# Reworking the per-bit decision of the top-256 threshold search, shifting the DVE/ACT counting split, and removing dead code

A Trainium2 kernel in raw Bass, reviewed for correctness before it was run.

## The reference

~~~python
import math
import jax
import jax.numpy as jnp
from jax import lax
import numpy as np
D_MODEL = 1024
BATCH = 1
SEQ = 4096
DEPTH = 1
DEC_BATCH = 8
DEC_SEQ = 16
PAST_LEN = 1024
CHUNK = 64
HEAD_DIM = 64
H_A = 8
KVH_A = 2
G_A = H_A // KVH_A
WINDOW = 128
WIN_CHUNKS = WINDOW // CHUNK
H_B = 8
KVH_B = 2
G_B = H_B // KVH_B
H_IDX = 4
D_IDX = 64
TOPK_MAX = 256
Q_BLOCK = 128
N_BUCKETS = 32
MAX_DIST = 128
H_TOT = H_A + H_B
D_A = H_A * HEAD_DIM
D_B = H_B * HEAD_DIM
D_MIX = D_A + D_B
EPS = 1e-6
SPLIT_SIZES = (D_A, KVH_A * HEAD_DIM, KVH_A * HEAD_DIM, D_A,
               D_B, KVH_B * HEAD_DIM, KVH_B * HEAD_DIM, D_B,
               H_IDX * D_IDX, D_IDX, H_IDX)
N_IN = sum(SPLIT_SIZES)
SPLIT_POINTS = tuple(int(c) for c in np.cumsum(SPLIT_SIZES)[:-1])
kernel_name = 'hybrid_stream_swa_sink_dsa_step'
def rms_norm(x, g):
    xf = x.astype(jnp.float32)
    y = xf * lax.rsqrt(jnp.mean(xf * xf, axis=-1, keepdims=True) + EPS)
    return (y * g.astype(jnp.float32)).astype(x.dtype)
def rel_bucket(rel):
    nb = N_BUCKETS // 2
    max_exact = nb // 2
    side = jnp.where(rel > 0, nb, 0)
    n = jnp.abs(rel)
    nf = jnp.maximum(n, 1).astype(jnp.float32)
    large = max_exact + (jnp.log(nf / max_exact) / math.log(MAX_DIST / max_exact)
                         * (nb - max_exact)).astype(jnp.int32)
    large = jnp.minimum(large, nb - 1)
    return side + jnp.where(n < max_exact, n, large)
def project(x, norm_g, w_in, qn_a, kn_a, qn_b, kn_b):
    b, t, _ = x.shape
    h = rms_norm(x, norm_g)
    p = h @ w_in
    qa, ka, va, ga, qb, kb, vb, gb, qi, ki, wi = jnp.split(p, SPLIT_POINTS, axis=-1)
    qa = rms_norm(qa.reshape(b, t, KVH_A, G_A, HEAD_DIM), qn_a)
    ka = rms_norm(ka.reshape(b, t, KVH_A, HEAD_DIM), kn_a)
    va = va.reshape(b, t, KVH_A, HEAD_DIM)
    qb = rms_norm(qb.reshape(b, t, KVH_B, G_B, HEAD_DIM), qn_b)
    kb = rms_norm(kb.reshape(b, t, KVH_B, HEAD_DIM), kn_b)
    vb = vb.reshape(b, t, KVH_B, HEAD_DIM)
    qi = qi.reshape(b, t, H_IDX, D_IDX)
    return qa, ka, va, ga, qb, kb, vb, gb, qi, ki, wi
def sink_attention(q, k, v, bias, mask, sink):
    s = jnp.einsum('...qhgd,...khd->...hgqk', q, k).astype(jnp.float32) * (HEAD_DIM ** -0.5)
    s = s + bias.astype(jnp.float32).transpose(2, 0, 1).reshape(KVH_A, G_A, bias.shape[0], bias.shape[1])
    s = jnp.where(mask, s, -jnp.inf)
    sk = sink.astype(jnp.float32).reshape(KVH_A, G_A, 1, 1)
    m = jnp.maximum(jnp.max(s, axis=-1, keepdims=True), sk)
    p = jnp.exp(s - m)
    w = p / (jnp.sum(p, axis=-1, keepdims=True) + jnp.exp(sk - m))
    return jnp.einsum('...hgqk,...khd->...qhgd', w.astype(v.dtype), v)
def swa_prompt(q, k, v, sink, rel_bias):
    b, t = q.shape[:2]
    n_c = t // CHUNK
    pad = WIN_CHUNKS * CHUNK
    band = pad + CHUNK
    kc = jnp.pad(k, ((0, 0), (pad, 0), (0, 0), (0, 0))).reshape(b, n_c + WIN_CHUNKS, CHUNK, KVH_A, HEAD_DIM)
    vc = jnp.pad(v, ((0, 0), (pad, 0), (0, 0), (0, 0))).reshape(b, n_c + WIN_CHUNKS, CHUNK, KVH_A, HEAD_DIM)
    kband = jnp.concatenate([kc[:, j:j + n_c] for j in range(WIN_CHUNKS + 1)], axis=2)
    vband = jnp.concatenate([vc[:, j:j + n_c] for j in range(WIN_CHUNKS + 1)], axis=2)
    qc = q.reshape(b, n_c, CHUNK, KVH_A, G_A, HEAD_DIM)
    rel = jnp.arange(band)[None, :] - pad - jnp.arange(CHUNK)[:, None]
    bias = rel_bias[rel_bucket(rel)][..., :H_A]
    key_pos = jnp.arange(n_c)[:, None] * CHUNK + jnp.arange(band)[None, :] - pad
    mask = (key_pos >= 0)[None, :, None, None, None, :]
    o = sink_attention(qc, kband, vband, bias, mask, sink)
    w_keep = min(WINDOW, t)
    return o.reshape(b, t, D_A), k[:, t - w_keep:], v[:, t - w_keep:]
def swa_step(q, k, v, ck, cv, sink, rel_bias):
    b, ds = q.shape[:2]
    w = ck.shape[1]
    kk = jnp.concatenate([ck, k], axis=1)
    vv = jnp.concatenate([cv, v], axis=1)
    rel = jnp.arange(w + ds)[None, :] - w - jnp.arange(ds)[:, None]
    bias = rel_bias[rel_bucket(rel)][..., :H_A]
    o = sink_attention(q, kk, vv, bias, True, sink)
    return o.reshape(b, ds, D_A), kk[:, ds:], vv[:, ds:]
def dsa_attend(q, qi, wi, k_all, v_all, ki_all, t_pos, topk, rel_bias):
    bsz, l_keys = k_all.shape[:2]
    q_chunk = t_pos // CHUNK
    adm = (jnp.arange(l_keys) // CHUNK)[None, None, :] <= q_chunk[None, :, None]
    r = jax.nn.relu(jnp.einsum('bqhe,ble->bqhl', qi, ki_all).astype(jnp.float32))
    score = jnp.einsum('bqhl,bqh->bql', r, wi.astype(jnp.float32))
    score = jnp.where(adm, score, -jnp.inf)
    _, idx = lax.top_k(score, topk)
    valid = (idx // CHUNK) <= q_chunk[None, :, None]
    bi = jnp.arange(bsz)[:, None, None]
    kg = k_all[bi, idx]
    vg = v_all[bi, idx]
    s = jnp.einsum('bqhgd,bqkhd->bqhgk', q, kg).astype(jnp.float32) * (HEAD_DIM ** -0.5)
    bias = rel_bias[rel_bucket(idx - t_pos[None, :, None])][..., H_A:].astype(jnp.float32)
    bias = bias.reshape(idx.shape[0], idx.shape[1], idx.shape[2], KVH_B, G_B).transpose(0, 1, 3, 4, 2)
    s = jnp.where(valid[:, :, None, None, :], s + bias, -jnp.inf)
    w = jax.nn.softmax(s, axis=-1)
    return jnp.einsum('bqhgk,bqkhd->bqhgd', w.astype(v_all.dtype), vg)
def dsa_prompt(q, k, v, qi, ki, wi, rel_bias):
    b, t = q.shape[:2]
    topk = min(TOPK_MAX, t // 4)
    n_qb = t // Q_BLOCK
    def to_blocks(a):
        return jnp.moveaxis(a.reshape((b, n_qb, Q_BLOCK) + a.shape[2:]), 1, 0)
    def block(args):
        qb, qib, wib, t0 = args
        t_pos = t0 + jnp.arange(Q_BLOCK)
        return dsa_attend(qb, qib, wib, k, v, ki, t_pos, topk, rel_bias)
    o = lax.map(block, (to_blocks(q), to_blocks(qi), to_blocks(wi), jnp.arange(n_qb) * Q_BLOCK))
    return jnp.moveaxis(o, 0, 1).reshape(b, t, D_B)
def dsa_step(q, k, v, qi, ki, wi, ck, cv, cki, rel_bias):
    b, ds = q.shape[:2]
    past = ck.shape[1]
    kk = jnp.concatenate([ck, k], axis=1)
    vv = jnp.concatenate([cv, v], axis=1)
    kki = jnp.concatenate([cki, ki], axis=1)
    topk = min(TOPK_MAX, (past + ds) // 4)
    t_pos = past + jnp.arange(ds)
    o = dsa_attend(q, qi, wi, kk, vv, kki, t_pos, topk, rel_bias)
    return o.reshape(b, ds, D_B)
def merge(oa, ga, ob, gb, w_out):
    y = jnp.concatenate([oa * jax.nn.silu(ga), ob * jax.nn.silu(gb)], axis=-1)
    return y @ w_out
def setup_inputs(seed: int = 0) -> dict:
    key = jax.random.key(seed)
    ks = jax.random.split(key, 16)
    f = jnp.float32
    w_win = min(WINDOW, PAST_LEN)
    return {
        'x_prompt': jax.random.normal(ks[0], (BATCH, SEQ, D_MODEL), f),
        'x_sample': jax.random.normal(ks[1], (DEC_BATCH, DEC_SEQ, D_MODEL), f),
        'cache_a_k': jax.random.normal(ks[2], (DEPTH, DEC_BATCH, w_win, KVH_A, HEAD_DIM), f),
        'cache_a_v': jax.random.normal(ks[3], (DEPTH, DEC_BATCH, w_win, KVH_A, HEAD_DIM), f),
        'cache_b_k': jax.random.normal(ks[4], (DEPTH, DEC_BATCH, PAST_LEN, KVH_B, HEAD_DIM), f),
        'cache_b_v': jax.random.normal(ks[5], (DEPTH, DEC_BATCH, PAST_LEN, KVH_B, HEAD_DIM), f),
        'cache_b_kidx': jax.random.normal(ks[6], (DEPTH, DEC_BATCH, PAST_LEN, D_IDX), f),
        'norm_g': 1.0 + 0.02 * jax.random.normal(ks[7], (DEPTH, D_MODEL), f),
        'w_in': jax.random.normal(ks[8], (DEPTH, D_MODEL, N_IN), f) * D_MODEL ** -0.5,
        'q_norm_a': 1.0 + 0.02 * jax.random.normal(ks[9], (DEPTH, HEAD_DIM), f),
        'k_norm_a': 1.0 + 0.02 * jax.random.normal(ks[10], (DEPTH, HEAD_DIM), f),
        'q_norm_b': 1.0 + 0.02 * jax.random.normal(ks[11], (DEPTH, HEAD_DIM), f),
        'k_norm_b': 1.0 + 0.02 * jax.random.normal(ks[12], (DEPTH, HEAD_DIM), f),
        'sink_a': 0.5 * jax.random.normal(ks[13], (DEPTH, H_A), f),
        'rel_bias': 0.5 * jax.random.normal(ks[14], (N_BUCKETS, H_TOT), f),
        'w_out': jax.random.normal(ks[15], (DEPTH, D_MIX, D_MODEL), f) * D_MIX ** -0.5,
    }
def reference(x_prompt, x_sample, cache_a_k, cache_a_v, cache_b_k, cache_b_v, cache_b_kidx,
              norm_g, w_in, q_norm_a, k_norm_a, q_norm_b, k_norm_b, sink_a, rel_bias, w_out):
    xp, xs = x_prompt, x_sample
    pa_k, pa_v, pb_k, pb_v, pb_ki = [], [], [], [], []
    sa_k, sa_v, sb_k, sb_v, sb_ki = [], [], [], [], []
    for l in range(DEPTH):
        lw = (norm_g[l], w_in[l], q_norm_a[l], k_norm_a[l], q_norm_b[l], k_norm_b[l])
        qa, ka, va, ga, qb, kb, vb, gb, qi, ki, wi = project(xp, *lw)
        oa, ka_keep, va_keep = swa_prompt(qa, ka, va, sink_a[l], rel_bias)
        ob = dsa_prompt(qb, kb, vb, qi, ki, wi, rel_bias)
        xp = xp + merge(oa, ga, ob, gb, w_out[l])
        pa_k.append(ka_keep)
        pa_v.append(va_keep)
        pb_k.append(kb)
        pb_v.append(vb)
        pb_ki.append(ki)
        qa, ka, va, ga, qb, kb, vb, gb, qi, ki, wi = project(xs, *lw)
        oa, ka_buf, va_buf = swa_step(qa, ka, va, cache_a_k[l], cache_a_v[l], sink_a[l], rel_bias)
        ob = dsa_step(qb, kb, vb, qi, ki, wi, cache_b_k[l], cache_b_v[l], cache_b_kidx[l], rel_bias)
        xs = xs + merge(oa, ga, ob, gb, w_out[l])
        sa_k.append(ka_buf)
        sa_v.append(va_buf)
        sb_k.append(kb)
        sb_v.append(vb)
        sb_ki.append(ki)
    return (xp, xs,
            jnp.stack(pa_k), jnp.stack(pa_v), jnp.stack(pb_k), jnp.stack(pb_v), jnp.stack(pb_ki),
            jnp.stack(sa_k), jnp.stack(sa_v), jnp.stack(sb_k), jnp.stack(sb_v), jnp.stack(sb_ki))
_drawn_inputs = setup_inputs
def setup_inputs(seed=0):
    import zlib
    import numpy as np
    out = dict(_drawn_inputs(seed))
    spreads = {}
    factors = {'norm_g': 2.834, 'q_norm_a': 8.0, 'q_norm_b': 8.0, 'k_norm_b': 3.133, 'sink_a': 64.0}
    for name, (base, spread) in spreads.items():
        noise = np.random.default_rng([zlib.crc32(name.encode()), seed]).standard_normal(out[name].shape)
        drawn = base * np.exp(spread * noise) if base else spread * noise
        out[name] = jnp.asarray(drawn.astype(out[name].dtype))
    for name, factor in factors.items():
        out[name] = (out[name] * factor).astype(out[name].dtype)
    return out
~~~

## The kernel before

This version passed the check below.

Parts that the change does not touch are left out, as marked.

~~~python
from contextlib import ExitStack
import numpy as np
import concourse.bass as bass
from concourse import mybir
F32 = mybir.dt.float32
BF16 = mybir.dt.bfloat16
I32 = mybir.dt.int32
ALU = mybir.AluOpType
ACT = mybir.ActivationFunctionType
AX = mybir.AxisListType
P = 128
D_MODEL = 1024
KC = D_MODEL // P
SEQ = 4096
BATCHES = 8
DEC = 16
PAST = 1024
CHUNK = 64
HD = 64
HEADS = 8
KVH = 2
GROUP = HEADS // KVH
IDX_HEADS = 4
WINDOW = 128
TOPK = 256
BUCKETS = 32
EPS = 1e-6
N_IN = 2884
TILES = SEQ // P
SAMPLE = TILES
STEP = 512
NEAR = 2 * P
NEG = -1e30
PAD = -3e38
FAR_MAX = SEQ
WIDE = FAR_MAX + NEAR
T_COLS = 10 * P
RAMP = 384
QA, KA, VA, GA = 0, 512, 640, 768
QB, KB, VB, GB = 1280, 1792, 1920, 2048
QI, KI, WI = 2560, 2816, 2880
HALF = 768
PQI, PKI, PWI = 1536, 1792, 1856
CLASSES = [(2 + 4 * c, min(6 + 4 * c, TILES), c + 1) for c in range(8)]
# ... lines 45 to 62 left out
def build(nc, x_prompt, x_sample, cache_a_k, cache_a_v, cache_b_k, cache_b_v, cache_b_kidx,
# ... lines 64 to 67 left out
    def scratch(name, shape, dt=F32):
        return nc.dram_tensor(name, shape, dt, kind="Internal").ap()
# ... lines 70 to 86 left out
def stage_one(nc, x_prompt, x_sample, norm_g, w_in, q_norm_a, k_norm_a, q_norm_b, k_norm_b,
# ... lines 88 to 90 left out
    with ExitStack() as ctx:
        def sb(name, shape, dt=F32):
            return ctx.enter_context(nc.sbuf_tensor(name, shape, dt))
        def sem(name):
            return ctx.enter_context(nc.semaphore(name))
# ... lines 96 to 103 left out
        qk = sb("qk", [P, 2 * 10 * HD])
        qkT = sb("qkT", [P, T_COLS])
        qiT = sb("qiT", [HD, IDX_HEADS * P])
        kiT = sb("kiT", [HD, P + SEQ + P])
        small = sb("small", [P, 64])
        score = sb("score", [P, WIDE])
        relu = sb("relu", [P, 2, STEP])
        pad = sb("pad", [P, 2 * STEP], BF16)
        picks = sb("picks", [P, WIDE], BF16)
        ties = sb("ties", [P, WIDE], BF16)
        bits = sb("bits", [P, 4], I32)
        stat = sb("stat", [P, 16])
        bank = ctx.enter_context(nc.psum_tensor("bank", [P, 8 * STEP], F32))
        row_sum, row_scale = small[:, 0:1], small[:, 1:2]
        head_sum, head_scale = small[:, 4:24], small[:, 24:44]
        row_mean, head_mean, power = small[:, 2:3], stat[:, 0:1], small[:, 44:64]
        square = ties[:, 0:2 * 2 * 10 * HD].bitcast(F32)
        means = sb("means", [P, 20])
        def pair(t):
            a, g = t // 4, t % 4
            return qk[:, a * 640 + g * P:a * 640 + (g + 1) * P]
        s_w = [sem(f"w_loaded_{c}") for c in range(KC)]
        s_const = sem("constants_loaded")
        s_wg = sem("w_scaled")
        s_cst = sem("constants_made")
# ... lines 129 to 152 left out
        PER_TILE = 7 * 16
        @block.sync
        def _(sp):
# ... lines 156 to 161 left out
            def load_x(t, src):
                sp.wait_ge(s_xt, t)
                sp.wait_ge(s_sq, t)
                sp.dma_start(x[:, :], src).then_inc(s_x, 16)
            def store_tile(t, last=None):
                sp.wait_ge(s_ev, 5 * t + 5)
                sp.dma_start(gates[bass.ds(t, 1)].rearrange("o p n -> (o p) n"), gate[:, :]).then_inc(s_st, 16)
# ... lines 169 to 180 left out
            def store_picks(t, width):
                sp.wait_ge(s_pick, t - 1)
                sp.dma_start(chosen[bass.ds(t, 1)].rearrange("o p n -> (o p) n")[:, 0:width], picks[:, 0:width]).then_inc(s_ms, 16)
            sp.dma_start(x[:, :], x_prompt[0, 0:P]).then_inc(s_x, 16)
            for c in range(KC):
# ... lines 186 to 208 left out
            sp.wait_ge(s_st, PER_TILE * TILES + 16 * 12)
            sp.wait_ge(s_ms, 16 * (TILES - 2))
        def stored(eng, t, first):
            if not first:
                eng.wait_ge(s_st, PER_TILE * t)
        @block.tensor
        def _(pe):
            pe.wait_ge(s_const, 16 * 6)
            def transpose_x(t, idx_done):
# ... lines 218 to 220 left out
                ins.then_inc(s_xt, 1)
            def project(t, first):
                if not first:
                    pe.wait_ge(s_qtc, t)
# ... lines 225 to 247 left out
            def score_tile(t, k, far, base):
                pe.wait_ge(s_qic, t + 1)
                pe.wait_ge(s_xc, t + 1)
                for n in range(4 * (far + 1)):
                    j, h = divmod(n, 4)
                    if n >= 2:
                        if h == 2:
                            pe.wait_ge(s_id, base * 4 + k * (4 * (far + 1)) + 4 * j + 1)
                        else:
                            done = 3 * j + h - 2 if h == 3 else 3 * (j - 1) + h + 2
                            pe.wait_ge(s_ir, base * 3 + k * (3 * (far + 1)) + done)
                    b = (6 + n % 2) * STEP
                    alone(pe)
                    if j < far:
                        ins = pe.matmul(bank[:, b:b + STEP], qiT[:, h * P:(h + 1) * P],
                                        kiT[:, P + j * STEP:P + (j + 1) * STEP], start=True, stop=True)
                    else:
                        ins = pe.matmul(bank[:, b:b + NEAR], qiT[:, h * P:(h + 1) * P],
                                        kiT[:, bass.ds(t * P, NEAR)], start=True, stop=True)
                    ins.then_inc(s_is, 1)
            transpose_x(0, None)
            for t in range(3):
                project(t, t == 0)
                if t < 2:
                    pe.wait_ge(s_xc, t + 1)
                    transpose_x(t + 1, None)
                transpose_qk(t)
            base = 0
            for b0, b1, far in CLASSES:
                per = far + 1
                with pe.Fori(b0, b1) as t:
                    k = t - b0
                    score_tile(t, k, far, base)
                    pe.wait_ge(s_ir, 3 * base + 3 * per * k + 3 * per)
                    transpose_x(t + 1, None)
                    project(t + 1, False)
                    transpose_qk(t + 1)
                base += per * (b1 - b0)
        def act_share(width):
            return 2 * (int(width * 0.5) // 2)
        @block.scalar
        def _(act):
            def prepare_x(t, first=False):
                act.wait_ge(s_x, 16 * t + 16)
                if not first:
                    act.wait_ge(s_rs, t)
                nc.scalar.activation(relu[:, :, :].rearrange("p a n -> p (a n)"), x[:, :], ACT.Square, accum_out=row_sum).then_inc(s_sq, 1)
                act.wait_ge(s_xt, t + 1)
                act.activation(xT[:, :], bank[:, 6 * STEP:8 * STEP], ACT.Copy).then_inc(s_xc, 1)
            def evacuate(t, first):
                act.wait_ge(s_rs, t + 1)
                stored(act, t, first)
                if not first:
                    act.wait_ge(s_qk, t)
                for need, n0, n1, dst, f in ((2, QA, GA, proj[:, 0:HALF], ACT.Copy),
                                             (3, GA, QB, gate[:, 0:512], ACT.Silu),
                                             (4, QB, GB, proj[:, HALF:2 * HALF], ACT.Copy),
                                             (5, GB, QI, gate[:, 512:1024], ACT.Silu),
                                             (6, QI, N_IN, proj[:, 2 * HALF:2 * HALF + 324], ACT.Copy)):
                    act.wait_ge(s_p, 6 * t + need)
                    act.activation(dst, bank[:, n0:n1], f, scale=row_scale).then_inc(s_ev, 1)
            def copy_qk(t):
# ... lines 310 to 323 left out
            def count(width, start):
                cols = act_share(width)
                for i in range(31):
                    act.wait_ge(s_cand, start + i + 1)
                    act.activation(ties[:, width - cols:width], score[:, width - cols:width], ACT.Sign,
                                   bias=stat[:, 8:9], scale=-1.0, accum_out=stat[:, 9:10]).then_inc(s_cnt, 1)
            prepare_x(0, True)
            for t in range(3):
# ... lines 332 to 348 left out
        def _(pool):
            step = Steps(pool, s_pool)
            step(pool.memset(power, -0.5))
            PER = 2
            def scales(t):
                step.shift = t * PER
                pool.wait_ge(s_sq, t + 1)
                alone(pool)
                step(pool.tensor_scalar(row_mean, row_sum, 1.0 / D_MODEL, EPS, ALU.mult, ALU.add))
                pool.tensor_tensor(row_scale, row_mean, power[:, 0:1], ALU.pow).then_inc(s_rs, 1)
                pool.wait_ge(s_hs, t + 1)
                alone(pool)
                step(pool.tensor_scalar(means[:, :], head_sum, 1.0 / HD, EPS, ALU.mult, ALU.add))
                pool.tensor_tensor(head_scale, means[:, :], power, ALU.pow).then_inc(s_hr, 1)
                step.n -= PER
            scales(0)
            with pool.Fori(1, SAMPLE + 1) as t:
                pool.wait_ge(s_ev, 5 * t)
                scales(t)
        @block.vector
        def _(dve):
# ... lines 370 to 376 left out
            for c in range(KC):
                dve.wait_ge(s_w[c], 16)
                dve.tensor_scalar(w[:, c, :], w[:, c, :], wg[:, c:c + 1], None, ALU.mult).then_inc(s_wg, 1)
            halves = proj[:, 0:2 * HALF].rearrange("p (a n) -> p a n", a=2)[:, :, 0:640]
            heads = [proj[:, a * HALF:a * HALF + 640].rearrange("p (h d) -> p h d", d=HD) for a in range(2)]
            qkh = qk[:, :].rearrange("p (a h d) -> p a h d", a=2, d=HD)
            def norms(t, first):
                dve.wait_ge(s_ev, 5 * t + 3)
                step(dve.tensor_tensor(square[:, 0:1280].rearrange("p (a n) -> p a n", a=2), halves, halves, ALU.mult))
                dve.tensor_reduce(head_sum, square[:, 0:1280].rearrange("p (h d) -> p h d", d=HD), AX.X, ALU.add).then_inc(s_hs, 1)
                dve.wait_ge(s_hr, t + 1)
                stored(dve, t, first)
                if not first:
                    dve.wait_ge(s_qt, t)
                for a in range(2):
# ... lines 392 to 396 left out
                    step(dve.tensor_tensor(qkh[:, a, HEADS:10], heads[a][:, HEADS:10], scale[:, HEADS:10], ALU.mult))
                dve.tensor_tensor(qkh, qkh, gain[:, :, :, :], ALU.mult).then_inc(s_qk, 1)
                dve.wait_ge(s_qt, t + 1)
                step(dve.tensor_copy(qiT[:, :], bank[0:HD, 3 * STEP:4 * STEP]))
                dve.tensor_copy(kiT[:, bass.ds((t + 1) * P, P)], bank[0:HD, 4 * STEP:4 * STEP + P]).then_inc(s_qic, 1)
            NORM_STEPS = 6
            def sum_scores(t, k, far, base):
                for j in range(far + 1):
                    width = STEP if j < far else NEAR
                    out = score[:, j * STEP:j * STEP + width]
                    for h in range(IDX_HEADS):
                        n = 4 * base + 4 * (far + 1) * k + 4 * j + h
                        weight = proj[:, PWI + h:PWI + h + 1]
                        if h == 0:
                            dve.wait_ge(s_is, n + 1)
                            b = (6 + (4 * j) % 2) * STEP
                            dve.tensor_scalar(out, bank[:, b:b + width], 0.0, weight, ALU.max, ALU.mult).then_inc(s_id, 1)
                        else:
                            m = 3 * base + 3 * (far + 1) * k + 3 * j + h
                            dve.wait_ge(s_ir, m)
                            dve.wait_ge(s_id, n)
                            dve.scalar_tensor_tensor(out, relu[:, (3 * j + h - 1) % 2, 0:width], weight, out,
                                                     ALU.mult, ALU.add).then_inc(s_id, 1)
                dve.wait_ge(s_id, 4 * base + 4 * (far + 1) * (k + 1))
                near = far * STEP
                step(dve.memset(score[0:CHUNK, near + NEAR - CHUNK:near + NEAR], PAD))
                alone(dve)
                step(dve.tensor_tensor(score[:, near - STEP:near], score[:, near - STEP:near],
                                       pad[:, bass.ds((3 - k) * P, STEP)], ALU.add))
            choose = top_keys(nc, dve, step, score, picks, ties, bits, stat, s_cand, s_cnt, act_share)
            for t in range(3):
                norms(t, t == 0)
            base = 0
            per_choice = CHOICE_STEPS
            n0 = step.n
            for b0, b1, far in CLASSES:
                per = far + 1
                width = far * STEP + NEAR
                with dve.Fori(b0, b1) as t:
                    step.n = n0
                    step.shift = (t - 2) * (2 + CHOICE_STEPS + NORM_STEPS)
                    sum_scores(t, t - b0, far, base)
                    last = choose(width, 31 * (t - 2), lambda: dve.wait_ge(s_ms, 16 * (t - 2)) if b0 > 2 else dve.wait_ge(s_ms, 16 * (t - 2)))
                    last.then_inc(s_pick, 1)
                    norms(t + 1, False)
                    assert step.n == n0 + 2 + CHOICE_STEPS + NORM_STEPS, step.n - n0
                base += per * (b1 - b0)
CHOICE_STEPS = 31 * 3 + 20
def top_keys(nc, dve, step, score, picks, ties, bits, stat, s_cand, s_cnt, act_share):
    found, cand, bit, flag = (bits[:, i:i + 1] for i in range(4))
    sign, rank, need, counted, total = (stat[:, i:i + 1] for i in range(5))
    over, least, value, left = (stat[:, i:i + 1] for i in (5, 6, 7, 10))
    act_cand, act_sum = stat[:, 8:9], stat[:, 9:10]
    def choose(width, start, picks_free):
        cols = act_share(width)
        mine = width - cols
        row, junk = score[:, 0:width], ties[:, 0:width]
        step(dve.tensor_scalar(junk, row, 0.0, 0.0, ALU.is_ge, ALU.add, accum_out=counted))
        step(dve.tensor_scalar(sign, counted, float(TOPK), None, ALU.is_ge))
        step(dve.tensor_scalar(rank, sign, float(TOPK - (width - TOPK + 1)), float(width - TOPK + 1), ALU.mult, ALU.add))
        step(dve.tensor_scalar(need, rank, -0.5 - cols / 2, None, ALU.add))
        step(dve.tensor_scalar(sign, sign, 2.0, -1.0, ALU.mult, ALU.add))
        step(dve.tensor_scalar(row, row, sign, None, ALU.mult))
        dve.memset(found, 0)
        for i in range(31):
            b = 30 - i
            if i == 0:
                dve.memset(act_cand.bitcast(I32), 1 << b).then_inc(s_cand, 1)
                dve.wait_ge(s_cand, start + 1)
            else:
                dve.scalar_tensor_tensor(act_cand.bitcast(I32), bit, 1 << b, found, ALU.bitwise_or, ALU.bitwise_or).then_inc(s_cand, 1)
                dve.tensor_tensor(found, found, bit, ALU.bitwise_or)
                dve.wait_ge(s_cand, start + i + 1)
            step(dve.tensor_scalar(ties[:, 0:mine], score[:, 0:mine], act_cand, 0.0, ALU.is_ge, ALU.add, accum_out=counted))
            dve.wait_ge(s_cnt, start + i + 1)
            step(dve.scalar_tensor_tensor(total, act_sum, -0.5, counted, ALU.mult, ALU.add))
            step(dve.tensor_scalar(bit, total, need, float(1 << b), ALU.is_ge, ALU.mult))
        step(dve.tensor_tensor(found, found, bit, ALU.bitwise_or))
        low = found.bitcast(F32)
        step(dve.tensor_scalar(junk, row, low, 0.0, ALU.is_gt, ALU.add, accum_out=over))
        step(dve.tensor_scalar(junk, row, low, -PAD, ALU.is_le, ALU.mult))
        alone(dve)
        step(dve.tensor_tensor_reduce(junk, row, junk, 1.0, -PAD, ALU.add, ALU.min, least))
        step(dve.tensor_tensor(flag, over, rank, ALU.is_ge))
        alone(dve)
        step(dve.copy_predicated(low, flag, least))
        step(dve.tensor_scalar(value, low, sign, None, ALU.mult))
        step(dve.tensor_scalar(row, row, sign, None, ALU.mult))
        picks_free()
        step(dve.tensor_scalar(picks[:, 0:width], row, value, 0.0, ALU.is_gt, ALU.add, accum_out=over))
        step(dve.tensor_scalar(junk, row, value, None, ALU.is_equal))
        step(dve.tensor_scalar(left, over, -1.0, float(TOPK), ALU.mult, ALU.add))
        step(dve.tensor_tensor_scan(row, junk, junk, 0.0, ALU.add, ALU.max))
        step(dve.scalar_tensor_tensor(junk, row, left, junk, ALU.is_le, ALU.mult))
        step(dve.tensor_tensor(picks[:, 0:width], picks[:, 0:width], junk, ALU.add))
        return dve.tensor_scalar(picks[:, 0:width], picks[:, 0:width], 1.0, -NEG, ALU.subtract, ALU.mult)
    return choose
def stage_two(nc, x_prompt, rel_bias, sink_a, w_out, one_hot, eye, qk_t, gates, values, chosen, ramp, y_prompt,
              a_k_prompt, a_v_prompt):
    with ExitStack() as ctx:
        def sb(name, shape, dt=F32):
            return ctx.enter_context(nc.sbuf_tensor(name, shape, dt))
        def sem(name):
            return ctx.enter_context(nc.semaphore(name))
# ... lines 501 to 526 left out
        bank = ctx.enter_context(nc.psum_tensor("bank2", [P, 8 * STEP], F32))
# ... lines 528 to 554 left out
        LOOPS = [(0, 1, 0)] + [(b0, (b1 - b0) // 2, far) for b0, b1, far in CLASSES]
# ... lines 556 to 570 left out
        def _(sp):
# ... lines 572 to 575 left out
            sp.dma_start(far_bias[:, :], bass.AP(rel_bias.tensor, 15 * 2 * HEADS + HEADS, [[0, P], [1, HEADS]])).then_inc(s_c, 16)
            def load_tile(t, u, far, first=False):
                tile = bass.ds(t, 1)
                s = s_load[u]
# ... lines 580 to 608 left out
            sp.dma_start(a_v_prompt[0, 0].rearrange("t h d -> t (h d)"), values[TILES - 1, :, 0:P]).then_inc(s_win, 16)
            def store(t, u, done):
                sp.wait_ge(s_used, done)
                sp.dma_start(y_prompt[0][bass.ds(t * P, P)], x[:, u, :]).then_inc(s_store[u], 16)
            total = units = 0
            for i, (b0, n, far) in enumerate(LOOPS):
                per = counts(far)["unit"]
                def one(t, done, next_far, used):
                    for u in range(2):
                        store(t + u, u, used + (u + 1) * per)
                        if next_far is not None:
                            sp.wait_ge(s_store[u], 8 * (done + 2))
                            load_tile(t + u + 2, u, next_far)
                if n > 1:
                    with sp.Fori(0, n - 1) as k:
                        one(b0 + 2 * k, total + 2 * k, far, units + 2 * per * k)
                one(b0 + 2 * (n - 1), total + 2 * (n - 1), LOOPS[i + 1][2] if i + 1 < len(LOOPS) else None,
                    units + 2 * per * (n - 1))
                total += 2 * n
                units += 2 * per * n
            for u in range(2):
                sp.wait_ge(s_store[u], 16 * (TILES // 2))
            sp.wait_ge(s_win, 32)
        @block.gpsimd
        def _(pool):
            pass
        def loads(far, total, k):
            return 16 * (7 * (total["tile"] // 2) + 6) + 16 * 7 * k
        @block.tensor
        def _(pe):
            pe.wait_ge(s_c, 16 * 5)
            pe.matmul(bank[0:2 * HEADS, 0:383], bias_in[:, :], hot_in[:, :], start=True, stop=True).then_inc(s_ramp, 1)
            pe.wait_ge(s_rampc, 1)
            def body(t, k, far, total):
                per_u = counts(far)
                for u in range(2):
                    n_unit = [0]
                    n_group = [0]
                    unit0 = start_of("unit", total, k, far, u)
                    group0 = start_of("group", total, k, far, u)
                    top0 = start_of("top", total, k, far, u)
                    first = u == 0 and far == 0
                    qu = q[:, u].rearrange("p a v g n -> p a (v g) n")
                    def open_slot():
                        n = n_unit[0]
                        n_unit[0] += 1
                        if not first or n >= 2:
                            pe.wait_ge(s_used, unit0 + n - 1)
                        return slots[n % 2]
# ... lines 658 to 694 left out
                    def apply_row(r):
# ... lines 696 to 711 left out
                        for g in range(far + 1):
                            def use(p, g=g):
                                for j in range(4 if g < far else 2):
                                    if g < far:
                                        vh = v[:, 4 * g + j + 1, kv]
                                    else:
                                        vh = v[:, bass.ds(t + u + j, 1), kv].rearrange("p o n -> p (o n)")
                                    ins = pe.matmul(o, p[:, j * P:(j + 1) * P], vh, start=(g == 0 and j == 0),
                                                    stop=(g == far and j == 1))
                                ins.then_inc(s_pv, 1)
                            group([held[:, g * STEP + j * P:g * STEP + (j + 1) * P] for j in range(4 if g < far else 2)], use)
                    pe.wait_ge(s_load[u], loads(far, total, k))
                    if first:
                        pe.wait_ge(s_wo, 48)
                    scores(0)
                    for r in range(10):
                        if r + 1 < 10:
                            scores(r + 1)
                        if r == 0 and not first:
                            pe.wait_ge(s_mix, total["tile"] + 2 * k + u)
                        apply_row(r)
                    flush()
                    pe.wait_ge(s_mix, total["tile"] + 2 * k + u + 1)
                    def done(p):
                        pass
                    for i in range(2):
                        n = n_group[0]
                        n_group[0] += 1
                        pe.wait_ge(s_tc, group0 + n - 1)
                        for j in range(4):
                            c = 4 * i + j
                            ins = pe.transpose(pT_bank[n % 2][:, j * P:(j + 1) * P], mix[:, c * P:(c + 1) * P], ident[:, :])
                        ins.then_inc(s_t, 1)
                    pe.wait_ge(s_tc, group0 + n_group[0])
                    for i in range(2):
                        s = open_slot()
                        for c in range(KC):
# ... lines 749 to 752 left out
            pairs(pe, body)
        @block.scalar
        def _(act):
            def body(t, k, far, total):
# ... lines 757 to 791 left out
        def _(dve):
# ... lines 793 to 809 left out
            def body(t, k, far, total):
# ... lines 811 to 813 left out
                for u in range(2):
                    unit0 = start_of("unit", total, k, far, u)
                    group0 = start_of("group", total, k, far, u)
                    top0 = start_of("top", total, k, far, u)
                    first = u == 0 and far == 0
                    n = 0
                    dve.wait_ge(s_load[u], loads(far, total, k))
                    near = mask[:, u, width - NEAR:width].unsqueeze(1).to_broadcast([P, HEADS, NEAR])
                    step(dve.tensor_tensor(near_bias[:, :, :], table[:, 1], near, ALU.add))
                    for r in range(10):
                        before = 0 if r < 2 else (2 * (r - 1) if r < 4 else 4 + (r - 3) * (far + 1))
                        if r >= 2 or not first:
                            dve.wait_ge(s_t, group0 + before)
                        held = row[:, r % 2, :]
                        if r < 2:
                            dve.wait_ge(s_unit, unit0 + n + 1)
                            heads = held[:, 0:4 * NEAR]
                            dve.tensor_tensor(heads, slots[n % 2], table[:, 0, r * GROUP:(r + 1) * GROUP, :].rearrange("p h n -> p (h n)"),
                                              ALU.add).then_inc(s_used, 1)
                            dve.wait_ge(s_used, unit0 + n + 1)
                            if first:
                                step(dve.memset(heads.rearrange("p (h n) -> p h n", h=GROUP)[:, :, 0:P], NEG))
                            step(dve.tensor_reduce(part[:, r % 2, 0:GROUP], heads.rearrange("p (h n) -> p h n", h=GROUP), AX.X, ALU.max))
                            step(dve.tensor_tensor(part[:, r % 2, 0:GROUP], part[:, r % 2, 0:GROUP], sink[:, r * GROUP:(r + 1) * GROUP], ALU.max))
                            if r >= 2 or not first:
                                pass
                            dve.tensor_scalar(top[:, r % 2, 0:GROUP], part[:, r % 2, 0:GROUP], -1.0, None, ALU.mult).then_inc(s_top, 1)
                            n += 1
                            continue
                        at = 0
                        for i, cols in enumerate(units):
                            dve.wait_ge(s_unit, unit0 + n + 1)
                            alone(dve)
                            more = near_bias[:, r - 2, :] if i == len(units) - 1 else mask[:, u, at:at + cols]
                            dve.tensor_tensor_reduce(held[:, at:at + cols], slots[n % 2][:, 0:cols], more, 1.0, PAD,
                                                     ALU.add, ALU.max, part[:, r % 2, i:i + 1]).then_inc(s_used, 1)
                            at += cols
                            n += 1
                        dve.wait_ge(s_used, unit0 + n)
                        dve.tensor_reduce(top[:, r % 2, 0:1], part[:, r % 2, 0:len(units)], AX.X, ALU.max, negate=True).then_inc(s_top, 1)
                    dve.wait_ge(s_exp, top0 + 10)
                    step(dve.tensor_tensor(lsum[:, 0:HEADS], lsum[:, 0:HEADS], lsink[:, :], ALU.add))
                    step(dve.reciprocal(rinv[:, :], lsum[:, :]))
                    dve.wait_ge(s_pv, start_of("applied", total, k, far, u) + per["applied"])
                    step(dve.tensor_tensor(mix[:, :].rearrange("p (h d) -> p h d", d=HD), out.rearrange("p (h d) -> p h d", d=HD),
                                           rinv[:, :].unsqueeze(2).to_broadcast([P, 2 * HEADS, HD]), ALU.mult))
                    dve.tensor_tensor(mix[:, :], mix[:, :], gate[:, u, :], ALU.mult).then_inc(s_mix, 1)
                    for i in range(2):
                        dve.wait_ge(s_unit, unit0 + n + 1)
# ... lines 863 to 865 left out
                        n += 1
            def counted(t, k, far, total):
                n0 = step.n
                if far:
# ... lines 870 to 877 left out
PAIR_STEPS = 16
NEW = BATCHES * DEC
S_WIDE = PAST + DEC
S_NEAR = WINDOW + DEC
S_TILES = PAST // P
def stage_three(nc, cache_b_kidx, eye, qi_t, ki_t, wi_new, chosen):
    with ExitStack() as ctx:
        def sb(name, shape, dt=F32):
            return ctx.enter_context(nc.sbuf_tensor(name, shape, dt))
        def sem(name):
            return ctx.enter_context(nc.semaphore(name))
        PAIRS = BATCHES // 2
        ident = sb("ident3", [P, P])
        cache = sb("kidx", [P, S_TILES, BATCHES, HD])
        kT = sb("kidxT", [P, PAIRS, S_WIDE])
        q = sb("qidx", [P, PAIRS, IDX_HEADS, P])
        weight = sb("widx", [P, IDX_HEADS])
        relu = sb("relu3", [P, 2, S_WIDE])
        score = sb("score3", [P, S_WIDE])
        picks = sb("picks3", [P, S_WIDE], BF16)
        ties = sb("ties3", [P, S_WIDE], BF16)
        bits = sb("bits3", [P, 4], I32)
        stat = sb("stat3", [P, 16])
        bank = ctx.enter_context(nc.psum_tensor("bank3", [P, 8 * STEP], F32))
        s_c = sem("ident_loaded3")
        s_z = sem("q_zeroed3")
        s_k = sem("cache_loaded3")
        s_q = sem("q_loaded3")
        s_t = sem("cache_transposed3")
        s_tc = sem("cache_transposed_copied3")
        s_is = sem("indexer_scored3")
        s_ir = sem("indexer_relu3")
        s_id = sem("indexer_summed3")
        s_cand = sem("candidate_ready3")
        s_cnt = sem("act_counted3")
        s_pick = sem("picks_ready3")
        s_out = sem("picks_stored3")
        s_dve = sem("dve_steps3")
        block = ctx.enter_context(nc.Block())
        def act_share(width):
            return width // 4 * 2
        @block.sync
        def _(sp):
            sp.dma_start(ident[:, :], eye).then_inc(s_c, 16)
# ... lines 922 to 930 left out
            sp.wait_ge(s_pick, 1)
            sp.dma_start(chosen[SAMPLE, :, 0:S_WIDE], picks[:, :]).then_inc(s_out, 16)
            sp.wait_ge(s_out, 16)
        @block.tensor
# ... lines 935 to 959 left out
        def _(act):
# ... lines 961 to 964 left out
            for h in range(1, IDX_HEADS):
# ... lines 966 to 968 left out
                act.activation(relu[:, h % 2, :], bank[:, 3 * (h % 2) * STEP:3 * (h % 2) * STEP + S_WIDE], ACT.Relu).then_inc(s_ir, 1)
            cols = act_share(S_WIDE)
            for i in range(31):
                act.wait_ge(s_cand, i + 1)
                act.activation(ties[:, S_WIDE - cols:], score[:, S_WIDE - cols:], ACT.Sign,
                               bias=stat[:, 8:9], scale=-1.0, accum_out=stat[:, 9:10]).then_inc(s_cnt, 1)
        @block.vector
        def _(dve):
            step = Steps(dve, s_dve)
            dve.memset(q[:, :, :, :], 0.0).then_inc(s_z, 1)
            for h in range(IDX_HEADS):
                if h == 0:
                    dve.wait_ge(s_is, 1)
                    dve.tensor_scalar(score[:, :], bank[:, 0:S_WIDE], 0.0, weight[:, 0:1], ALU.max, ALU.mult).then_inc(s_id, 1)
                else:
                    dve.wait_ge(s_ir, h)
                    dve.scalar_tensor_tensor(score[:, :], relu[:, h % 2, :], weight[:, h:h + 1], score[:, :],
                                             ALU.mult, ALU.add).then_inc(s_id, 1)
                dve.wait_ge(s_id, h + 1)
            choose = top_keys(nc, dve, step, score, picks, ties, bits, stat, s_cand, s_cnt, act_share)
            choose(S_WIDE, 0, lambda: None).then_inc(s_pick, 1)
def stage_four(nc, x_sample, cache_a_k, cache_a_v, cache_b_k, cache_b_v, rel_bias, sink_a, w_out, eye,
               qk_t, gates, values, chosen, ramp, y_sample, a_k_sample, a_v_sample):
    with ExitStack() as ctx:
        def sb(name, shape, dt=F32):
            return ctx.enter_context(nc.sbuf_tensor(name, shape, dt))
        def sem(name):
            return ctx.enter_context(nc.semaphore(name))
        caches = ((cache_a_k, cache_a_v, WINDOW), (cache_b_k, cache_b_v, PAST))
        w = sb("wo4", [P, KC, D_MODEL])
        ident = sb("ident4", [P, P])
        table = sb("table4", [P, 2, HEADS, S_NEAR])
# ... lines 1001 to 1020 left out
        bank = ctx.enter_context(nc.psum_tensor("bank4", [P, 8 * STEP], F32))
# ... lines 1022 to 1047 left out
        KEY_GROUPS = 2 + 2 * BATCHES
# ... lines 1049 to 1085 left out
        @block.gpsimd
        def _(pool):
            pool.memset(q[:, :, :, :], 0.0).then_inc(s_z, 1)
            pool.wait_ge(s_z, 1)
            pool.wait_ge(s_c, 16 * 6)
            for a in range(2):
                for vh in range(KVH):
                    if a == 1:
                        pool.wait_ge(s_unit, 8)
                    part_rows = slice(vh * HD, (vh + 1) * HD)
                    for b in range(BATCHES):
                        cols = slice(b * DEC, (b + 1) * DEC)
                        pool.tensor_copy(q[part_rows, vh * GROUP:(vh + 1) * GROUP, b, cols], q_in[part_rows, a, :, cols]).then_inc(s_q, 1)
        @block.tensor
        def _(pe):
# ... lines 1101 to 1213 left out
        def _(dve):
# ... lines 1215 to 1221 left out
            for r, (a, h) in enumerate(rows):
# ... lines 1223 to 1231 left out
                dve.tensor_tensor_reduce(held[:, far:width], slot[:, far:width], table[:, a, h, :], 1.0, PAD,
                                         ALU.add, ALU.max, part[:, 1:2]).then_inc(s_used, 1)
                dve.wait_ge(s_used, r + 1)
                if r >= 2:
                    dve.wait_ge(s_exp, r - 1)
                other = part[:, 0:1] if far else sink[:, h:h + 1]
                step(dve.tensor_tensor(part[:, 2:3], part[:, 1:2], other, ALU.max))
                dve.tensor_scalar(top[:, r % 2:r % 2 + 1], part[:, 2:3], -1.0, None, ALU.mult).then_inc(s_top, 1)
                if h % GROUP == 3:
                    n = r // 4
# ... lines 1242 to 1247 left out
                    dve.tensor_tensor(mix[:, n * GROUP * HD:(n + 1) * GROUP * HD].rearrange("p (h d) -> p h d", d=HD),
                                      o_bank[:, 0:GROUP * HD].rearrange("p (h d) -> p h d", d=HD),
                                      rinv[:, heads].unsqueeze(2).to_broadcast([P, GROUP, HD]), ALU.mult).then_inc(s_mix, 1)
            dve.wait_ge(s_mix, 4)
            dve.wait_ge(s_w, 48)
            dve.tensor_tensor(mix[:, :], mix[:, :], gate[:, :], ALU.mult).then_inc(s_gated, 1)
            for i in range(2):
                dve.wait_ge(s_unit, 17 + i)
                xs = x[:, i * STEP:(i + 1) * STEP]
                dve.tensor_tensor(xs, slots[i][:, 0:STEP], xs, ALU.add).then_inc(s_sum, 1)
_INS = ["x_prompt", "x_sample", "cache_a_k", "cache_a_v", "cache_b_k", "cache_b_v", "cache_b_kidx", "norm_g",
        "w_in", "q_norm_a", "k_norm_a", "q_norm_b", "k_norm_b", "sink_a", "rel_bias", "w_out"]
_OUTS = [(1, SEQ, D_MODEL), (BATCHES, DEC, D_MODEL),
# ... lines 1261 to 1264 left out
def kernel(**inputs):
# ... lines 1266 to 1271 left out
    args = [nc.dram_tensor(n, a.shape, mybir.dt.from_np(a.dtype), kind="ExternalInput").ap() for n, a in arrays.items()]
    outs = [nc.dram_tensor(f"out_{i}", s, F32, kind="ExternalOutput").ap() for i, s in enumerate(_OUTS)]
# ... lines 1274 to 1277 left out
~~~

## The change

The top-256 search finds a threshold over 31 bits, with VectorE and ScalarE each counting part of the row. The change takes work off the path after ScalarE's count arrives: VectorE now turns its own count into a limit first, so one instruction compares ScalarE's sum with that limit and emits the bit's weight from a constant table. ScalarE's share of the row rises from 0.50 to 0.57 in the prompt stage, to balance the two engines. Leftover empty functions and unused names are removed.

~~~diff
--- before.py
+++ after.py
@@ -112,8 +112,9 @@
         picks = sb("picks", [P, WIDE], BF16)
         ties = sb("ties", [P, WIDE], BF16)
         bits = sb("bits", [P, 4], I32)
         stat = sb("stat", [P, 16])
+        weights = sb("weights", [P, 31])
         bank = ctx.enter_context(nc.psum_tensor("bank", [P, 8 * STEP], F32))
         row_sum, row_scale = small[:, 0:1], small[:, 1:2]
         head_sum, head_scale = small[:, 4:24], small[:, 24:44]
         row_mean, head_mean, power = small[:, 2:3], stat[:, 0:1], small[:, 44:64]
@@ -283,9 +284,9 @@
                     project(t + 1, False)
                     transpose_qk(t + 1)
                 base += per * (b1 - b0)
         def act_share(width):
-            return 2 * (int(width * 0.5) // 2)
+            return 2 * (int(width * 0.57) // 2)
         @block.scalar
         def _(act):
             def prepare_x(t, first=False):
                 act.wait_ge(s_x, 16 * t + 16)
@@ -422,40 +423,42 @@
                 step(dve.memset(score[0:CHUNK, near + NEAR - CHUNK:near + NEAR], PAD))
                 alone(dve)
                 step(dve.tensor_tensor(score[:, near - STEP:near], score[:, near - STEP:near],
                                        pad[:, bass.ds((3 - k) * P, STEP)], ALU.add))
-            choose = top_keys(nc, dve, step, score, picks, ties, bits, stat, s_cand, s_cnt, act_share)
+            choose = top_keys(nc, dve, step, score, picks, ties, bits, stat, weights, s_cand, s_cnt, act_share)
             for t in range(3):
                 norms(t, t == 0)
             base = 0
-            per_choice = CHOICE_STEPS
             n0 = step.n
             for b0, b1, far in CLASSES:
                 per = far + 1
                 width = far * STEP + NEAR
                 with dve.Fori(b0, b1) as t:
                     step.n = n0
                     step.shift = (t - 2) * (2 + CHOICE_STEPS + NORM_STEPS)
                     sum_scores(t, t - b0, far, base)
-                    last = choose(width, 31 * (t - 2), lambda: dve.wait_ge(s_ms, 16 * (t - 2)) if b0 > 2 else dve.wait_ge(s_ms, 16 * (t - 2)))
+                    last = choose(width, 31 * (t - 2),
+                                  lambda: dve.wait_ge(s_ms, 16 * (t - 2)))
                     last.then_inc(s_pick, 1)
                     norms(t + 1, False)
                     assert step.n == n0 + 2 + CHOICE_STEPS + NORM_STEPS, step.n - n0
                 base += per * (b1 - b0)
 CHOICE_STEPS = 31 * 3 + 20
-def top_keys(nc, dve, step, score, picks, ties, bits, stat, s_cand, s_cnt, act_share):
+def top_keys(nc, dve, step, score, picks, ties, bits, stat, weights, s_cand, s_cnt, act_share):
     found, cand, bit, flag = (bits[:, i:i + 1] for i in range(4))
-    sign, rank, need, counted, total = (stat[:, i:i + 1] for i in range(5))
+    sign, rank, need, counted = (stat[:, i:i + 1] for i in range(4))
     over, least, value, left = (stat[:, i:i + 1] for i in (5, 6, 7, 10))
-    act_cand, act_sum = stat[:, 8:9], stat[:, 9:10]
+    act_cand, act_sum, limit = stat[:, 8:9], stat[:, 9:10], stat[:, 11:12]
+    for i in range(31):
+        step(dve.memset(weights[:, i:i + 1], float(1 << (30 - i))))
     def choose(width, start, picks_free):
         cols = act_share(width)
         mine = width - cols
         row, junk = score[:, 0:width], ties[:, 0:width]
         step(dve.tensor_scalar(junk, row, 0.0, 0.0, ALU.is_ge, ALU.add, accum_out=counted))
         step(dve.tensor_scalar(sign, counted, float(TOPK), None, ALU.is_ge))
         step(dve.tensor_scalar(rank, sign, float(TOPK - (width - TOPK + 1)), float(width - TOPK + 1), ALU.mult, ALU.add))
-        step(dve.tensor_scalar(need, rank, -0.5 - cols / 2, None, ALU.add))
+        step(dve.tensor_scalar(need, rank, -2.0, float(1 + cols), ALU.mult, ALU.add))
         step(dve.tensor_scalar(sign, sign, 2.0, -1.0, ALU.mult, ALU.add))
         step(dve.tensor_scalar(row, row, sign, None, ALU.mult))
         dve.memset(found, 0)
         for i in range(31):
@@ -467,11 +470,11 @@
                 dve.scalar_tensor_tensor(act_cand.bitcast(I32), bit, 1 << b, found, ALU.bitwise_or, ALU.bitwise_or).then_inc(s_cand, 1)
                 dve.tensor_tensor(found, found, bit, ALU.bitwise_or)
                 dve.wait_ge(s_cand, start + i + 1)
             step(dve.tensor_scalar(ties[:, 0:mine], score[:, 0:mine], act_cand, 0.0, ALU.is_ge, ALU.add, accum_out=counted))
+            step(dve.tensor_scalar(limit, counted, 2.0, need, ALU.mult, ALU.add))
             dve.wait_ge(s_cnt, start + i + 1)
-            step(dve.scalar_tensor_tensor(total, act_sum, -0.5, counted, ALU.mult, ALU.add))
-            step(dve.tensor_scalar(bit, total, need, float(1 << b), ALU.is_ge, ALU.mult))
+            step(dve.scalar_tensor_tensor(bit, act_sum, limit, weights[:, i:i + 1], ALU.is_le, ALU.mult))
         step(dve.tensor_tensor(found, found, bit, ALU.bitwise_or))
         low = found.bitcast(F32)
         step(dve.tensor_scalar(junk, row, low, 0.0, ALU.is_gt, ALU.add, accum_out=over))
         step(dve.tensor_scalar(junk, row, low, -PAD, ALU.is_le, ALU.mult))
@@ -628,11 +631,8 @@
                 units += 2 * per * n
             for u in range(2):
                 sp.wait_ge(s_store[u], 16 * (TILES // 2))
             sp.wait_ge(s_win, 32)
-        @block.gpsimd
-        def _(pool):
-            pass
         def loads(far, total, k):
             return 16 * (7 * (total["tile"] // 2) + 6) + 16 * 7 * k
         @block.tensor
         def _(pe):
@@ -731,10 +731,8 @@
                             pe.wait_ge(s_mix, total["tile"] + 2 * k + u)
                         apply_row(r)
                     flush()
                     pe.wait_ge(s_mix, total["tile"] + 2 * k + u + 1)
-                    def done(p):
-                        pass
                     for i in range(2):
                         n = n_group[0]
                         n_group[0] += 1
                         pe.wait_ge(s_tc, group0 + n - 1)
@@ -834,10 +832,8 @@
                             if first:
                                 step(dve.memset(heads.rearrange("p (h n) -> p h n", h=GROUP)[:, :, 0:P], NEG))
                             step(dve.tensor_reduce(part[:, r % 2, 0:GROUP], heads.rearrange("p (h n) -> p h n", h=GROUP), AX.X, ALU.max))
                             step(dve.tensor_tensor(part[:, r % 2, 0:GROUP], part[:, r % 2, 0:GROUP], sink[:, r * GROUP:(r + 1) * GROUP], ALU.max))
-                            if r >= 2 or not first:
-                                pass
                             dve.tensor_scalar(top[:, r % 2, 0:GROUP], part[:, r % 2, 0:GROUP], -1.0, None, ALU.mult).then_inc(s_top, 1)
                             n += 1
                             continue
                         at = 0
@@ -897,8 +893,9 @@
         picks = sb("picks3", [P, S_WIDE], BF16)
         ties = sb("ties3", [P, S_WIDE], BF16)
         bits = sb("bits3", [P, 4], I32)
         stat = sb("stat3", [P, 16])
+        weights = sb("weights3", [P, 31])
         bank = ctx.enter_context(nc.psum_tensor("bank3", [P, 8 * STEP], F32))
         s_c = sem("ident_loaded3")
         s_z = sem("q_zeroed3")
         s_k = sem("cache_loaded3")
@@ -984,9 +981,9 @@
                     dve.wait_ge(s_ir, h)
                     dve.scalar_tensor_tensor(score[:, :], relu[:, h % 2, :], weight[:, h:h + 1], score[:, :],
                                              ALU.mult, ALU.add).then_inc(s_id, 1)
                 dve.wait_ge(s_id, h + 1)
-            choose = top_keys(nc, dve, step, score, picks, ties, bits, stat, s_cand, s_cnt, act_share)
+            choose = top_keys(nc, dve, step, score, picks, ties, bits, stat, weights, s_cand, s_cnt, act_share)
             choose(S_WIDE, 0, lambda: None).then_inc(s_pick, 1)
 def stage_four(nc, x_sample, cache_a_k, cache_a_v, cache_b_k, cache_b_v, rel_bias, sink_a, w_out, eye,
                qk_t, gates, values, chosen, ramp, y_sample, a_k_sample, a_v_sample):
     with ExitStack() as ctx:
~~~

## The check

The check is the build for the chip, then a run in the instruction-level simulator with its race detector on. The run must end, and the outputs must be finite and agree with the reference within bounds. The ways it can end:

A. it passes
B. a data race: two accesses to the same memory (SBUF, PSUM or DRAM) that nothing orders, a PSUM bank conflict among them
C. a semaphore race: a wait that different increments can meet, or an increment or clear that is not ordered with a wait and can change what the wait sees
D. deadlock or hang: instructions wait on each other for ever, whether the build finds the cycle, the simulator stops, or the run times out
E. NaN or inf turns up in an output or on the way
F. wrong values: finite, but they differ from the reference by more than the check allows
G. a read of memory that was never written or still holds another tile's data, or an access out of bounds
H. the build refuses the kernel: no space, an operand or instruction that the hardware rules do not allow, or a check of the builder such as low-precision accumulation
I. the chip stops the program with an error

## The review, before the run

**Algebra of the decision.** The old test was `-0.5*act_sum + counted >= rank - 0.5 - cols/2`. Multiplying by -2 gives `act_sum <= 2*counted - 2*rank + 1 + cols`. The new `need` is `-2*rank + (1 + cols)` and `limit` is `2*counted + need`, so the test is identical. All values are integers below about 2^14, hence exact in fp32. The bit weight is `weights[:, i] = 1 << (30 - i)`, which matches `b = 30 - i`. The product is 0 or a power of two up to 2^30, exact when written to the int32 `bit`.

**Operand forms.** `tensor_scalar(limit, counted, 2.0, need, mult, add)` has an immediate first and a pointer second. `sum_scores` already uses that form. `scalar_tensor_tensor` with a pointer scalar and `is_le`, `mult` already exists in the tie selection. Int32 output from fp32 inputs was already used by `tensor_scalar` into `bit` and `tensor_tensor` into `flag`. Both SBUF inputs start at partition 0.

**`act_sum` and `act_cand` across engines.**
- ACT writes `stat[:, 9:10]` and increments `s_cnt`; DVE waits `start + i + 1` before the only reader, the new bit instruction.
- ACT's next write needs the following `s_cand` increment. DVE issues that after the step wait on `bit`.
- DVE overwrites `act_cand` only after `s_cnt` shows that ACT has read it.
- Only the arithmetic moved ahead of the `s_cnt` wait, and it reads `counted` and `need`, both DVE data.

**`limit`, column 11.** `found`, `rank`, `left` and the rest use other columns, and column 4 (`total`) is simply retired. Its write is wrapped in `step`, so the pointer-scalar read cannot be stale. The next trip rewrites it only after the reader's step. ACT writes column 9 while DVE writes column 11; the bytes are disjoint.

**`weights`.** It is filled once by 31 stepped memsets outside the `Fori`, before the first `choose`. All 31 columns are written and nothing rewrites them. It costs 124 bytes per partition. The stage-one buffers that are visible, plus estimates for the omitted ones, come to roughly 185 KiB, so space should remain.

**Step counts.**
- Each trip still has three steps (count, limit, bit), so `CHOICE_STEPS = 31 * 3 + 20` holds.
- Outside the trips there are six steps before the loop and the same tail as before.
- The 31 memset steps come before `n0 = step.n`, so they are absorbed into the base and the per-tile shift of 121 stays right.
- `s_dve` ends near 3,700, below the 3,776 that `s_st` already reaches.

**The 0.57 split.** Both engines call the same `act_share`. For width 768, `cols` is 436 and `mine` is 332; DVE writes `ties[:, 0:332]` and ACT writes `ties[:, 332:768]`. For width 4352, `cols` is 2480 and `mine` is 1872. `cols` is always even, and the two slices meet without overlap. The full-width `junk` writes come before the first `s_cand` or after the last `s_cnt`. In each trip of the loop, `norms` reuses `ties` as `square` only after the search.

**Ties.** An element equal to the candidate counts as one half in ACT's part, as before. A single such element is still decided correctly because of the 0.5 margin. Exact zeros are common after the ReLU, but every candidate has a set bit, so it is never zero. PAD is not at the threshold rank: at `t = 2` at most 448 of 768 entries are masked, against rank 513.

**Removals.** `per_choice` and `total` have no visible reader, and both branches of the `s_ms` conditional were the same. `done` was defined after `flush()`, so the earlier helpers could not have used it. Stage two's gpsimd body was empty, and stage three shows no gpsimd body between its sync and tensor blocks, which suggests the block does not need one.

**Least trust.** The new bit instruction, which mixes fp32 inputs, a pointer scalar and an int32 output after two waits. Each piece has a precedent in code that passed. Omitted lines could hide a use of a removed name or a clash with `weights`, but nothing visible points to one.

A 93%, B 1.5%, C 0.5%, D 1%, E 0.5%, F 1.5%, G 0.5%, H 1%, I 0.5%.

Forecast: A.

## The result

The version passed the check.

## Why

The evidence is one pass of the version after the change, plus the pass of the version before it. No run with a part left out is shown, so the account below rests on the code.

**The rewritten test is the same test.** The old one asked for `counted - act_sum/2 >= rank - 0.5 - cols/2`. Multiplied by -2 it becomes `act_sum <= 2*counted - 2*rank + 1 + cols`. The new `need` holds `-2*rank + (1 + cols)`, from `rank, -2.0, float(1 + cols)`. The line for `limit` adds twice `counted`, and `ALU.is_le` compares. The numbers are integers of a few thousand, exact in fp32. Keeping `is_ge`, or dropping the factor 2 on `counted`, would have made it a different test, which could have steered bits wrongly.

**The weight matches its bit.** Column `i` holds `1 << (30 - i)`, and the loop uses `b = 30 - i`. The product is 0 or a power of two, so its int32 output is exact. A table in ascending order would have built the wrong threshold.

**Order between the engines.** Only work on VectorE's own data moved ahead of `dve.wait_ge(s_cnt, start + i + 1)`. The sole reader of `act_sum` stays behind that wait. ScalarE writes the sum again only after the next `s_cand` increment, and VectorE issues that after the step on `bit`. Reading `act_sum` in the `limit` line would have raced with ScalarE.

**`limit` as a pointer scalar.** Its write is wrapped in `step`, and it has column 11 to itself in the lines shown. Without the wrapper, no semaphore in the lines shown would order the write before its read by the bit instruction: the wait on `s_cnt` between them follows ScalarE's count, not this write.

**Step counts.** There are 6 steps before the loop, 3 in each of 31 trips and 14 after it: 113, which is `CHOICE_STEPS`. The 31 table memsets run in `top_keys`, before `n0 = step.n`. Inside `choose` they would have made 144 and tripped the assert at build.

**The split.** Both engines take `cols` from one `act_share`. At width 768 VectorE counts columns 0 to 331 and ScalarE 332 to 767. `need` uses the same `cols`, so, apart from equal elements, a different share cancels out of the test.

**Ties inside ScalarE's share.** An equal element contributes 0 to the sum, if `Sign` gives 0 there, and so counts one half. One tie costs 0.5, which the margin absorbs. Two or more can reject the true threshold. All lower bits are then accepted, and the search ends one bit pattern below it. `flag` (`over` against `rank`) then holds, and `copy_predicated(low, flag, least)` replaces the threshold with `least`. That is the true value only if no masked entry comes out lower once the 3e38 held in the bf16 `junk` is added to it. If the bf16 `pad` tile is filled with `PAD`, its masked columns hold the same rounded number with the opposite sign, the sum is 0, and `least` is wrong for such rows where `sign` is 1. The fill of `pad` is among the lines left out. The sequence is unchanged from the version before, so the larger share adds no new kind of case.

The evidence does not settle whether the inputs ever reach that tie repair, whether it is right on rows with masked columns, whether the new split is faster, or how much SBUF is spare. The bodies of `Steps` and `alone` are among the lines left out, so their waits are inferred from use.

## On a chip

The Trainium skill's page "VectorE: DVE Perf Modes" reports that on trn2 a `[P,1]` statistic from `tensor_reduce`, used by the next VectorE instruction as a scalar operand, is read stale with no semaphore between the two. `limit` depends on `step` supplying that wait, and no chip run is shown. The gain from the 0.57 share is also open, since no timing is shown.

## The review in hindsight

The forecast was right. The deciding step was to rewrite the old inequality into the new one and then check that `limit` uses only VectorE's data, with the reader of `act_sum` still behind `s_cnt`. Counting three steps a trip, and placing the 31 memsets before `n0`, closed another route to failure.

One real gap stands in the paragraph on ties: "A single such element is still decided correctly because of the 0.5 margin." It stops at one tie. Two equal elements in ScalarE's share lower the count by 1 and can reject the true threshold, and a larger share makes that easier to meet. Code the review did not cite addresses this: the `over`, `least`, `flag` and `copy_predicated` sequence, which replaces a threshold one bit pattern low with `least`. Whether `least` is right on rows with masked columns depends on the fill of `pad`, which is not shown.

The remark that `cols` is always even was not needed for the comparison, which holds for any `cols`.

## What to carry to other kernels

When a comparison is rescaled to shorten the path after another engine's result, redo the algebra with its sign flip, and check that only local operands moved above the wait. When work is split differently between engines that count equal elements differently, follow two or more ties through to whatever repairs them, and check that repair on masked entries in the dtypes it uses. For new instructions around a loop with counted semaphore steps, recount the trip and see whether the additions fall before the base count is taken.
